# Layer-norm reciprocal standard deviation moved from a GpSimd power to a ScalarE square root and a VectorE reciprocal, with its semaphores and constants

A Trainium2 kernel in raw Bass, reviewed for correctness before it was run.

## The reference

~~~python
import math
import jax, jax.numpy as jnp
from jax import lax
import numpy as np
D_MODEL = 1024
BATCH = 1
SEQ = 1024
DEPTH = 2
CHUNK = 64
N_META = 16
DA_HEADS = 4
DA_HEAD_DIM = 64
DA_QK_W = DA_HEADS * 2 * DA_HEAD_DIM
DA_V_W = DA_HEADS * 2 * DA_HEAD_DIM
SW_HEADS = 8
SW_KV_HEADS = 2
SW_GROUP = SW_HEADS // SW_KV_HEADS
SW_HEAD_DIM = 64
SW_Q_W = SW_HEADS * SW_HEAD_DIM
SW_KV_W = SW_KV_HEADS * SW_HEAD_DIM
WINDOW = 128
WIN_CHUNKS = WINDOW // CHUNK
N_BUCKETS = 32
MAX_DISTANCE = 128
N_BIAS_HEADS = DA_HEADS + SW_HEADS
D_FF = ((8 * D_MODEL // 3 + 255) // 256) * 256
OFF_AK = DA_QK_W
OFF_AV = 2 * DA_QK_W
OFF_BQ = OFF_AV + DA_V_W
OFF_BK = OFF_BQ + SW_Q_W
OFF_BV = OFF_BK + SW_KV_W
OFF_GA = OFF_BV + SW_KV_W
OFF_GB = OFF_GA + D_MODEL
D_IN = OFF_GB + D_MODEL
ALPHA = (2 * DEPTH) ** 0.25
BETA = (8 * DEPTH) ** -0.25
LN_EPS = 1e-5
RMS_EPS = 1e-5
Q_BLOCK = 128
NEG_INF = -1e30
kernel_name = 'hybrid_diffattn_swa_sinks_streaming_encoder'
def layer_norm(x, g, b):
    xf = x.astype(jnp.float32)
    mu = jnp.mean(xf, -1, keepdims=True)
    var = jnp.mean(jnp.square(xf - mu), -1, keepdims=True)
    return ((xf - mu) * lax.rsqrt(var + LN_EPS) * g + b).astype(x.dtype)
def rel_bucket(rel):
    half = N_BUCKETS // 2
    max_exact = half // 2
    base = jnp.where(rel > 0, half, 0)
    n = jnp.abs(rel)
    nf = jnp.maximum(n, 1).astype(jnp.float32)
    large = max_exact + (jnp.log(nf / max_exact) / math.log(MAX_DISTANCE / max_exact)
                         * (half - max_exact)).astype(jnp.int32)
    large = jnp.minimum(large, half - 1)
    return base + jnp.where(n < max_exact, n, large)
def diff_attention(aq, ak, av, pos, chunk, table, lam, lam_init, subln_g):
    B, L = aq.shape[0], aq.shape[1]
    q = aq.reshape(B, L, DA_HEADS, 2, DA_HEAD_DIM) * (DA_HEAD_DIM ** -0.5)
    k = ak.reshape(B, L, DA_HEADS, 2, DA_HEAD_DIM)
    v = av.reshape(B, L, DA_HEADS, 2 * DA_HEAD_DIM)
    def attend(args):
        qb, qpos, qchunk = args
        s = jnp.einsum('bqhmd,bkhmd->bhmqk', qb, k).astype(jnp.float32)
        bias = table[rel_bucket(pos[None, :] - qpos[:, None])]
        s = s + jnp.transpose(bias, (2, 0, 1)).astype(jnp.float32)[None, :, None]
        visible = chunk[None, :] <= qchunk[:, None]
        s = jnp.where(visible, s, NEG_INF)
        p = jax.nn.softmax(s, axis=-1)
        a = p[:, :, 0] - lam * p[:, :, 1]
        return jnp.einsum('bhqk,bkhe->bqhe', a.astype(v.dtype), v)
    o_meta = attend((q[:, :N_META], pos[:N_META], chunk[:N_META]))
    nb = (L - N_META) // Q_BLOCK
    qr = q[:, N_META:].reshape(B, nb, Q_BLOCK, DA_HEADS, 2, DA_HEAD_DIM).swapaxes(0, 1)
    pr = pos[N_META:].reshape(nb, Q_BLOCK)
    cr = chunk[N_META:].reshape(nb, Q_BLOCK)
    o_real = lax.map(attend, (qr, pr, cr))
    o_real = o_real.swapaxes(0, 1).reshape(B, L - N_META, DA_HEADS, 2 * DA_HEAD_DIM)
    o = jnp.concatenate([o_meta, o_real], axis=1)
    of = o.astype(jnp.float32)
    of = of * lax.rsqrt(jnp.mean(jnp.square(of), -1, keepdims=True) + RMS_EPS)
    o = (of * subln_g * (1.0 - lam_init)).astype(av.dtype)
    return o.reshape(B, L, DA_V_W)
def head_bias(table, qpos, kpos):
    b = table[rel_bucket(kpos[:, None, :] - qpos[:, :, None])]
    n, qn, kn = b.shape[0], b.shape[1], b.shape[2]
    return jnp.transpose(b, (0, 3, 1, 2)).reshape(n, SW_KV_HEADS, SW_GROUP, qn, kn).astype(jnp.float32)
def gqa_sink_attend(q, k, v, bias, valid, sink):
    s = jnp.einsum('bnqkgd,bnskd->bnkgqs', q, k).astype(jnp.float32) + bias[None]
    s = jnp.where(valid[None, :, None, None], s, NEG_INF)
    sk = sink.astype(jnp.float32)[None, None, :, :, None, None]
    m = jnp.maximum(jnp.max(s, -1, keepdims=True), sk)
    p = jnp.exp(s - m)
    p = p / (jnp.sum(p, -1, keepdims=True) + jnp.exp(sk - m))
    return jnp.einsum('bnkgqs,bnskd->bnqkgd', p.astype(v.dtype), v)
def window_keys(kc, km):
    nc = kc.shape[1]
    kpad = jnp.concatenate([jnp.zeros_like(kc[:, :WIN_CHUNKS - 1]), kc], axis=1)
    wins = jnp.concatenate([kpad[:, w:w + nc] for w in range(WIN_CHUNKS)], axis=2)
    meta = jnp.broadcast_to(km[:, None], (kc.shape[0], nc) + km.shape[1:])
    return jnp.concatenate([meta, wins], axis=2)
def swa_sinks(bq, bk, bv, pos, table, sinks):
    B, L = bq.shape[0], bq.shape[1]
    q = bq.reshape(B, L, SW_KV_HEADS, SW_GROUP, SW_HEAD_DIM) * (SW_HEAD_DIM ** -0.5)
    k = bk.reshape(B, L, SW_KV_HEADS, SW_HEAD_DIM)
    v = bv.reshape(B, L, SW_KV_HEADS, SW_HEAD_DIM)
    sink = sinks.reshape(SW_KV_HEADS, SW_GROUP)
    pm = pos[:N_META][None]
    o_m = gqa_sink_attend(q[:, None, :N_META], k[:, None, :N_META], v[:, None, :N_META],
                          head_bias(table, pm, pm), jnp.ones((1, 1, N_META), bool), sink)
    nc = (L - N_META) // CHUNK
    qc = q[:, N_META:].reshape(B, nc, CHUNK, SW_KV_HEADS, SW_GROUP, SW_HEAD_DIM)
    kc = k[:, N_META:].reshape(B, nc, CHUNK, SW_KV_HEADS, SW_HEAD_DIM)
    vc = v[:, N_META:].reshape(B, nc, CHUNK, SW_KV_HEADS, SW_HEAD_DIM)
    kw = window_keys(kc, k[:, :N_META])
    vw = window_keys(vc, v[:, :N_META])
    qpos = pos[N_META:].reshape(nc, CHUNK)
    win_chunk = jnp.arange(nc)[:, None] - (WIN_CHUNKS - 1) + jnp.arange(WIN_CHUNKS)[None, :]
    win_pos = N_META + (win_chunk[:, :, None] * CHUNK + jnp.arange(CHUNK)[None, None, :]).reshape(nc, WIN_CHUNKS * CHUNK)
    kpos = jnp.concatenate([jnp.broadcast_to(pos[:N_META][None], (nc, N_META)), win_pos], axis=1)
    valid = jnp.concatenate([jnp.ones((nc, N_META), bool), jnp.repeat(win_chunk >= 0, CHUNK, axis=1)], axis=1)
    o_r = gqa_sink_attend(qc, kw, vw, head_bias(table, qpos, kpos), valid[:, None, :], sink)
    return jnp.concatenate([o_m.reshape(B, N_META, SW_Q_W), o_r.reshape(B, L - N_META, SW_Q_W)], axis=1)
def hybrid_layer(x, pos, chunk, rel_bias, w_in, lq1, lk1, lq2, lk2, subln_g, sinks,
                 w_pa, w_pb, w_out, ln1_g, ln1_b, w_ffn_in, w_ffn_out, ln2_g, ln2_b, lam_init):
    h = jnp.einsum('bld,de->ble', x, w_in)
    aq, ak, av, bq, bk, bv, ga, gb = jnp.split(
        h, [OFF_AK, OFF_AV, OFF_BQ, OFF_BK, OFF_BV, OFF_GA, OFF_GB], axis=-1)
    lam = (jnp.exp(jnp.sum(lq1.astype(jnp.float32) * lk1.astype(jnp.float32)))
           - jnp.exp(jnp.sum(lq2.astype(jnp.float32) * lk2.astype(jnp.float32))) + lam_init)
    ya = jnp.einsum('ble,ed->bld', diff_attention(aq, ak, av, pos, chunk, rel_bias[:, :DA_HEADS],
                                                  lam, lam_init, subln_g), w_pa)
    yb = jnp.einsum('ble,ed->bld', swa_sinks(bq, bk, bv, pos, rel_bias[:, DA_HEADS:], sinks), w_pb)
    merged = jax.nn.sigmoid(ga) * ya + jax.nn.sigmoid(gb) * yb
    mix = jnp.einsum('bld,de->ble', merged, w_out)
    x = layer_norm(ALPHA * x + mix, ln1_g, ln1_b)
    gu = jnp.einsum('bld,df->blf', x, w_ffn_in)
    g, u = jnp.split(gu, [D_FF], axis=-1)
    f = jnp.einsum('blf,fd->bld', jax.nn.silu(g) * u, w_ffn_out)
    return layer_norm(ALPHA * x + f, ln2_g, ln2_b)
def setup_inputs(seed: int = 0) -> dict:
    key = jax.random.key(seed)
    ks = jax.random.split(key, 24)
    def nrm(k, shape, scale):
        return jax.random.normal(k, shape, jnp.float32) * scale
    return {
        'x': nrm(ks[0], (BATCH, SEQ, D_MODEL), 1.0),
        'meta_tokens': nrm(ks[1], (N_META, D_MODEL), 1.0),
        'ln_in_g': 1.0 + nrm(ks[2], (D_MODEL,), 0.05),
        'ln_in_b': nrm(ks[3], (D_MODEL,), 0.05),
        'rel_bias': nrm(ks[4], (N_BUCKETS, N_BIAS_HEADS), 0.5),
        'w_in': nrm(ks[5], (DEPTH, D_MODEL, D_IN), D_MODEL ** -0.5),
        'lambda_q1': nrm(ks[6], (DEPTH, DA_HEAD_DIM), 0.1),
        'lambda_k1': nrm(ks[7], (DEPTH, DA_HEAD_DIM), 0.1),
        'lambda_q2': nrm(ks[8], (DEPTH, DA_HEAD_DIM), 0.1),
        'lambda_k2': nrm(ks[9], (DEPTH, DA_HEAD_DIM), 0.1),
        'subln_g': 1.0 + nrm(ks[10], (DEPTH, 2 * DA_HEAD_DIM), 0.05),
        'sinks': nrm(ks[11], (DEPTH, SW_HEADS), 0.5),
        'w_proj_a': nrm(ks[12], (DEPTH, DA_V_W, D_MODEL), BETA * DA_V_W ** -0.5),
        'w_proj_b': nrm(ks[13], (DEPTH, SW_Q_W, D_MODEL), BETA * SW_Q_W ** -0.5),
        'w_out': nrm(ks[14], (DEPTH, D_MODEL, D_MODEL), BETA * D_MODEL ** -0.5),
        'ln1_g': 1.0 + nrm(ks[15], (DEPTH, D_MODEL), 0.05),
        'ln1_b': nrm(ks[16], (DEPTH, D_MODEL), 0.05),
        'w_ffn_in': nrm(ks[17], (DEPTH, D_MODEL, 2 * D_FF), D_MODEL ** -0.5),
        'w_ffn_out': nrm(ks[18], (DEPTH, D_FF, D_MODEL), BETA * D_FF ** -0.5),
        'ln2_g': 1.0 + nrm(ks[19], (DEPTH, D_MODEL), 0.05),
        'ln2_b': nrm(ks[20], (DEPTH, D_MODEL), 0.05),
    }
def reference(x, meta_tokens, ln_in_g, ln_in_b, rel_bias, w_in, lambda_q1, lambda_k1,
              lambda_q2, lambda_k2, subln_g, sinks, w_proj_a, w_proj_b, w_out, ln1_g, ln1_b,
              w_ffn_in, w_ffn_out, ln2_g, ln2_b):
    B = x.shape[0]
    meta = jnp.broadcast_to(meta_tokens[None].astype(x.dtype), (B, N_META, D_MODEL))
    h = layer_norm(jnp.concatenate([meta, x], axis=1), ln_in_g, ln_in_b)
    L = h.shape[1]
    pos = jnp.arange(L, dtype=jnp.int32)
    chunk = jnp.where(pos < N_META, 0, 1 + (pos - N_META) // CHUNK)
    for l in range(DEPTH):
        lam_init = 0.8 - 0.6 * math.exp(-0.3 * l)
        h = hybrid_layer(h, pos, chunk, rel_bias, w_in[l], lambda_q1[l], lambda_k1[l],
                         lambda_q2[l], lambda_k2[l], subln_g[l], sinks[l], w_proj_a[l],
                         w_proj_b[l], w_out[l], ln1_g[l], ln1_b[l], w_ffn_in[l], w_ffn_out[l],
                         ln2_g[l], ln2_b[l], lam_init)
    return h[:, N_META:]
_drawn_inputs = setup_inputs
def setup_inputs(seed=0):
    import zlib
    import numpy as np
    out = dict(_drawn_inputs(seed))
    spreads = {}
    factors = {'meta_tokens': 2.742,
     'lambda_q1': 64.0,
     'lambda_k1': 8.0,
     'lambda_q2': 8.0,
     'lambda_k2': 8.0,
     'subln_g': 8.0,
     'sinks': 35.375}
    for name, (base, spread) in spreads.items():
        noise = np.random.default_rng([zlib.crc32(name.encode()), seed]).standard_normal(out[name].shape)
        drawn = base * np.exp(spread * noise) if base else spread * noise
        out[name] = __import__('jax').numpy.asarray(drawn.astype(out[name].dtype))
    for name, factor in factors.items():
        out[name] = (out[name] * factor).astype(out[name].dtype)
    return out
~~~

## The kernel before

This version passed the check below.

Parts that the change does not touch are left out, as marked.

~~~python
import math
import numpy as np
import concourse.bass as bass
from concourse import mybir
F32 = mybir.dt.float32
F32R = mybir.dt.float32r
ALU = mybir.AluOpType
ACT = mybir.ActivationFunctionType
P = 128
DEPTH = 2
D = 1024
KT = D // P
META = 16
SEQ = 1024
TOK = META + SEQ
CHUNK = 64
DA_HEADS, SW_HEADS, SW_KV = 4, 8, 2
HD = 64
D_FF = 2816
FT = D_FF // P
FGROUPS = (8, 8, 6)
ALPHA = (2 * DEPTH) ** 0.25
LN_EPS = 1e-5
RMS_EPS = 1e-5
NEG = -1e30
N_BUCKETS, MAX_DISTANCE = 32, 128
N_BIAS = DA_HEADS + SW_HEADS
CH = [(0, 348), (348, 346), (694, 346)]
NCH = len(CH)
CW = 348
V_SLABS = 7
DA_SLABS = 8
SW_SLABS = 3
M_SLABS = 3 * KT
O_SLABS = KT
S_DA = V_SLABS
S_SW = S_DA + DA_SLABS
S_M = S_SW + SW_SLABS
S_O = S_M + M_SLABS
S_F = S_O + O_SLABS
SLABS = S_F + sum(2 * n + KT for n in FGROUPS)
TILES = 1 + SEQ // P
Q0 = [0] + [META + P * t for t in range(TILES - 1)]
NQ = [META] + [P] * (TILES - 1)
HEADS = DA_HEADS + SW_HEADS // SW_KV
BOFF = TOK - 1
BW = TOK + P
WOFF, WW = 2 * P + META, 3 * P + META
DCOL = TOK - P
SWD, SWF, SWD1, SWN, SWW = 64, 192, 208, 336, 352
SWP = 64
PC_LAM, PC_SUB, PC_SINK, PC_G1, PC_B1, PC_G2, PC_B2 = 0, 1, 2, 10, 18, 26, 34
NPAR = 42
# ... lines 54 to 85 left out
G_DA, G_M = 3 * S_DA, 3 * S_M
G_O = G_M + 12 * KT
G_F = G_O + 3 * O_SLABS
GR = Groups(3 * SLABS + 3 * KT, range(G_DA, G_M))
# ... lines 90 to 112 left out
TRB = [0]
# ... lines 114 to 149 left out
def ln_steps():
    return [(c if c < NCH else None, c - 1 if c else None) for c in range(NCH + 1)]
def bucket_onehot():
    half, exact = N_BUCKETS // 2, N_BUCKETS // 4
# ... lines 154 to 159 left out
def build(nc, xT, wst, par, lnin, lamv, table, onehot, eye, outT):
    def sem(name):
        return nc.alloc_semaphore(name)
# ... lines 163 to 190 left out
    T, _ = place("T", [P, 2, TOK])
    swb, _ = place("swb", [P, 2, 2, SWW])
    acc, _ = place("acc", [P, TOK])
    scr, _ = place("scr", [P, 6 * CW])
    scr_at = top[0] - 4 * 6 * CW
    pr2, o = place("pr2", [P, 2, TOK], at=scr_at)
    assert o <= top[0]
    pr = [pr01[:, 0], pr01[:, 1], pr2[:, :]]
    ident, _ = place("ident", [P, P])
    ones, _ = place("ones", [P, P])
    parb, _ = place("parb", [P, DEPTH, NPAR])
    cur, _ = place("cur", [P, NPAR])
    lng, _ = place("lng", [P, 2 * KT])
    stat, _ = place("stat", [P, 3, 16])
    lams, _ = place("lams", [P, DEPTH, 2])
    cst, _ = place("cst", [P, CW])
    assert top[0] <= 229344, top[0]
    SQ, VAR, RSTD, HALF = 0, 4 * CW, 5 * CW, 3 * CW
    scb = [nc.alloc_psum_tensor(f"scores{m}", [P, 2 * 512], F32) for m in range(2)]
    bank = [scb[b // 2][:, 512 * (b % 2):512 * (b % 2) + 512] for b in range(4)]
    bank += [nc.alloc_psum_tensor(f"bank{i}", [P, 512], F32)[:, :] for i in range(4, 8)]
    TB, OB = bank[6], bank[7]
    turning = [bank[6], bank[5]]
    brows = nc.dram_tensor("brows", [N_BIAS, BW], F32, kind="Internal").ap()
    drep = nc.dram_tensor("drep", [DA_HEADS, P, BW], F32, kind="Internal").ap()
    wrep = nc.dram_tensor("wrep", [SW_HEADS, P, WW], F32, kind="Internal").ap()
    raw_landed = [sem("raw_landed0"), sem("raw_landed1")]
    whi_ready, wlo_ready, group_ready = sem("whi_ready"), sem("wlo_ready"), sem("group_ready")
    bank_free = [sem(f"bank_free{i}") for i in range(6)]
    vtr_ready, vtr_used = sem("vtr_ready"), sem("vtr_used")
    bias_landed = [sem("bias_landed0"), sem("bias_landed1")]
    sbias_landed = [sem("sbias_landed0"), sem("sbias_landed1")]
    scores_ready, scores_used, part_max, nmx_ready = (
        sem("scores_ready"), sem("scores_used"), sem("part_max"), sem("nmx_ready"))
    exp_ready, sink_exp, den_ready, recip_ready, coef_ready, a_ready = (
        sem("exp_ready"), sem("sink_exp"), sem("den_ready"), sem("recip_ready"), sem("coef_ready"),
        sem("a_ready"))
    tr_ready, tr_evac, av_ready, sq_o, ms_ready, rms_ready, o_ready = (
        sem("tr_ready"), sem("tr_evac"), sem("av_ready"), sem("sq_o"), sem("ms_ready"), sem("rms_ready"),
        sem("o_ready"))
    at_clear, pad_ready, cur_ready = sem("at_clear"), sem("pad_ready"), sem("cur_ready")
    ghi_ready, g_ready, merged = sem("ghi_ready"), sem("g_ready"), sem("merged")
    hhi_ready, h_ready, y_ready = sem("hhi_ready"), sem("h_ready"), sem("y_ready")
    acc_done, mean_ready, xc_ready, sq_ready, sq_summed, var_ready, rstd_ready = (
        sem("acc_done"), sem("mean_ready"), sem("xc_ready"), sem("sq_ready"), sem("sq_summed"), sem("var_ready"),
        sem("rstd_ready"))
    xn_ready, xf_ready, xhi_ready, x_ready = sem("xn_ready"), sem("xf_ready"), sem("xhi_ready"), sem("x_ready")
    in_landed, par_landed, brow_landed, rep_landed, out_landed = (
        sem("in_landed"), sem("par_landed"), sem("brow_landed"), sem("rep_landed"), sem("out_landed"))
    cst_ready, lam_sum, lam_exp, lam_ready, brow_psum, brow_ready, mask_ready = (
        sem("cst_ready"), sem("lam_sum"), sem("lam_exp"), sem("lam_ready"), sem("brow_psum"), sem("brow_ready"),
        sem("mask_ready"))
    pe_waits, dve_waits, pool_waits = sem("pe_waits"), sem("dve_waits"), sem("pool_waits")
    BACC = 1 + NCH * KT
    MACC = 1 + NCH * (KT - 1)
    block = nc.Block()
    block.__enter__()
    @block.sync
    def _(sp):
        for dst, src in ((ident, eye), (parb, par), (lng, lnin), (tab, table), (oh, onehot)):
            sp.dma_start(dst[:], src).then_inc(par_landed, 16)
        sp.dma_start(lamb[:], lamv.partition_broadcast(P)).then_inc(par_landed, 16)
        for c0, cw in CH:
            sp.dma_start(y[:, :, c0:c0 + cw], xT[:, :, c0:c0 + cw]).then_inc(in_landed, 16)
        sp.dma_start(wraw[:, 0], wst[0]).then_inc(raw_landed[0], 16)
# ... lines 256 to 275 left out
    def _(pe):
        X, G = (xhi, xlo), (ghi, glo)
        for primed in (group_ready, scores_ready, tr_ready):
            pe.sem_inc(primed, 1)
        def group(src, k0, nk, slot, c, g, tiles=None):
            _, b, uses = g
            c0, cw = CH[c]
            pe.wait_ge(bank_free[b], past(uses))
            hi, lo = src
            for k in range(k0, k0 + nk):
# ... lines 286 to 288 left out
                for n, (w, x) in enumerate(((whi, hi), (whi, lo), (wlo, hi))):
                    mm = pe.matmul(bank[b][:, 0:cw], w[:, slot, k], x[:, k, c0:c0 + cw],
                                   start=(k == k0 and n == 0), stop=(k == k0 + nk - 1 and n == 2))
            mm.then_inc(group_ready, 1)
        def layer_norm(n):
            def mean(c):
                c0, cw = CH[c]
                pe.wait_ge(acc_done, at_least(n * BACC + (MACC + c + 1)))
                if c:
                    pe.wait_ge(xc_ready, at_least(n * 24 + 8 * c))
                pe.matmul(OB[:, 0:cw], ones[:, :], acc[:, c0:c0 + cw], start=True, stop=True) \
                    .then_inc(mean_ready, 1)
            mean(0)
            for c, (_, cw) in enumerate(CH):
                for k in range(KT):
                    e = 8 * c + k
                    if k == KT - 1 and c + 1 < NCH:
                        mean(c + 1)
                    pe.wait_ge(sq_ready, at_least(n * 24 + (e + 1)))
                    if k == 0 and c:
                        pe.wait_ge(var_ready, at_least(n * 3 + c))
                    pe.matmul(TB[:, 0:cw], ones[:, :], scr[:, SQ + (e % 4) * CW:SQ + (e % 4) * CW + cw],
                              start=(k == 0), stop=(k == KT - 1)).then_inc(sq_summed, 1)
        def scores(L, hh, i, reg):
            q0, nq, qp = Q0[i], NQ[i], hh % 2
            t = tile(L, hh, i, reg)
            kp = qp if is_da(hh) else 0
            for m in range(2):
                rows = slice(HD * m, HD * m + HD)
                q = Q[rows, qp, q0:q0 + nq]
                if t.c or m:
                    pe.wait_ge(scores_used, past(t * 2 + (m - 1)))
                    if i == 0:
# ... lines 322 to 350 left out
        def transposes(L, st, n, reg):
# ... lines 352 to 355 left out
            else:
                pe.wait_ge(exp_ready, at_least(t * 2 + 2))
            if not is_da(hh) and i >= 2:
                pe.wait_ge(pad_ready, at_least(Lin(1, [(L, 1)])))
            for b0 in range(0, len(bl), 4):
# ... lines 361 to 405 left out
                        if c == 0:
                            pe.wait_ge(wlo_ready, at_least(slabn(L, s, 4, reg) + 1))
                        group(X, 0, KT, s % 2, c, fill_group(L, hh, so, c, reg))
                if n >= 1:
                    out_transpose(L, st, n - 1, reg)
                if 0 <= n < len(st):
                    values(L, st, n, reg)
        pe.wait_ge(par_landed, 96)
        for j, (c0, cw) in enumerate(((0, 512), (512, 512), (1024, BW - 1024))):
            mm = pe.matmul(bank[j][0:N_BIAS, 0:cw], tab[:, :], oh[:, c0:c0 + cw], start=True, stop=True)
        mm.then_inc(brow_psum, 1)
        pe.wait_ge(brow_ready, 1)
        pe.wait_ge(cst_ready, 2)
        layer_norm(Lin(0))
        with pe.Fori(0, DEPTH) as L:
            for s in range(V_SLABS):
                pe.wait_ge(wlo_ready, at_least(slabn(L, s) + 1))
                for c in range(NCH):
                    group(X, 0, KT, s % 2, c, GR.at(L, 3 * s + c), Lin(0, [(L, 48)]) if s == 0 else None)
                if 1 <= s <= 5:
                    v = s - 1
                    for c in range(NCH):
                        _, b, uses = GR.at(L, 3 * v + c)
                        pe.wait_ge(bank_free[b], past(uses + 1))
                    for b in range(3):
# ... lines 431 to 447 left out
            with pe.Fori(0, KT // 2) as m:
                for r in range(2):
                    for gate in range(2):
                        s = S_M + 3 * r + gate
                        pe.wait_ge(wlo_ready, at_least(slabn(L, s, 6, m) + 1))
                        for c in range(NCH):
                            group(X, 0, KT, s % 2, c, GR.at(L, G_M + 12 * r + 3 * gate + c, 24, m))
                    s = S_M + 3 * r + 2
                    pe.wait_ge(wlo_ready, at_least(slabn(L, s, 6, m) + 1))
                    for c in range(NCH):
                        if r == 0:
                            pe.wait_ge(g_ready, at_least(Lin(8 * c + 8, [(L, 48)])))
                        for ab in range(2):
                            group(G, 4 * ab, 4, s % 2, c, GR.at(L, G_M + 12 * r + 6 + 2 * c + ab, 24, m))
            with pe.Fori(0, O_SLABS // 2) as m:
                for r in range(2):
                    pe.wait_ge(wlo_ready, at_least(slabn(L, S_O + r, 2, m) + 1))
                    for c in range(NCH):
                        if r == 0:
                            pe.wait_ge(g_ready, at_least(Lin(24 + 8 * c + 8, [(L, 48)])))
# ... lines 468 to 470 left out
            for n in FGROUPS:
                with pe.Fori(0, n) as t:
                    for r in range(2):
                        pe.wait_ge(wlo_ready, at_least(slabn(L, s + r, 2, t) + 1))
                        for c in range(NCH):
                            group(X, 0, KT, (s + r) % 2, c, GR.at(L, g + 3 * r + c, 6, t),
                                  Lin(24, [(L, 48)]) if hs == 0 and r == 0 else None)
                s, g, hs = s + 2 * n, g + 6 * n, hs + n
                pe.wait_ge(h_ready, past(Lin(3 * hs, [(L, 3 * FT)])))
                pe.sem_inc(pe_waits, 1)
                with pe.Fori(0, KT // 2) as m:
                    for r in range(2):
                        pe.wait_ge(wlo_ready, at_least(slabn(L, s + r, 2, m) + 1))
                        for c in range(NCH):
                            group(G, 0, n, (s + r) % 2, c, GR.at(L, g + 3 * r + c, 6, m))
                s, g = s + KT, g + 3 * KT
            layer_norm(Lin(2, [(L, 2)]))
    @block.scalar
    def _(act):
# ... lines 490 to 496 left out
        def evac(g, dst, c, func=ACT.Copy, scale=1.0):
            count, b, _ = g
            act.wait_ge(group_ready, past(count + 1))
            act.activation(dst, bank[b][:, 0:CH[c][1]], func, scale=scale).then_inc(bank_free[b], 1)
        def layer_norm(n, gb, k0):
            for c, d in ln_steps():
                if c is not None:
                    c0, cw = CH[c]
                    for k in range(KT):
                        e = 8 * c + k
                        act.wait_ge(xc_ready, at_least(n * 24 + (e + 1)))
                        if e >= 4:
                            act.wait_ge(sq_summed, at_least(n * 24 + (e - 3)))
                        act.activation(scr[:, SQ + (e % 4) * CW:SQ + (e % 4) * CW + cw], y[:, k, c0:c0 + cw],
                                       ACT.Square).then_inc(sq_ready, 1)
                if d is not None:
                    c0, cw = CH[d]
                    for k in range(KT):
                        act.wait_ge(xf_ready, at_least(n * 24 + (8 * d + k + 1)))
                        act.activation(xhi[:, k, c0:c0 + cw], y[:, k, c0:c0 + cw], ACT.Copy).then_inc(xhi_ready, 1)
        def load_bias(buf, h):
            for p0, c0, c1 in ((0, 0, TOK - CHUNK), (CHUNK, TOK - CHUNK, TOK)):
                src = bass.AP(tensor=drep.tensor, offset=h * (P * BW) + (p0 * (BW - 1) + BOFF - DCOL + c0),
                              ap=[[BW - 1, P - p0], [1, c1 - c0]])
                act.dma_start(T[p0:P, buf, c0:c1], src).then_inc(bias_landed[buf], 16)
        def load_window_bias(j):
            for p0, p1, c0, w, d0 in ((0, CHUNK, 0, CHUNK, -CHUNK),
                                      (0, P, SWD, CHUNK, 0), (CHUNK, P, SWD + CHUNK, CHUNK, CHUNK),
                                      (0, P, SWF, META, -(META + P)),
                                      (0, P, SWD1, CHUNK, 0), (CHUNK, P, SWD1 + CHUNK, CHUNK, CHUNK),
# ... lines 527 to 530 left out
        def exps(L, hh, i, reg):
# ... lines 532 to 534 left out
            for m in range(2):
                nmx = stat[0:nq, par, 2 + m:3 + m]
                act.activation(pr[par][0:nq, m, c0:c1], pr[par][0:nq, m, c0:c1], ACT.Exp, bias=nmx,
                               accum_out=stat[0:nq, par, 4 + m:5 + m]).then_inc(exp_ready, 1)
            if not is_da(hh):
                act.activation(stat[0:nq, par, 6:8], stat[0:nq, par, 6:8], ACT.Exp).then_inc(sink_exp, 1)
        def attention(L, hhs, reg):
            st = steps(hhs)
            for n in range(-2, len(st) + 1):
                if n + 2 < len(st) and st[n + 2][1] == 0:
                    hh = st[n + 2][0]
                    act.wait_ge(scores_used, past(tile(L, hh, 0, reg) * 2))
                    if is_da(hh):
                        load_bias((hh + 1) % 2, reg * 2 + 1 if hh == 0 else reg * (-2) + 2)
                    elif hh < HEADS - 1:
                        load_window_bias(hh + 1 - DA_HEADS)
                if n >= 1 and is_da(st[n - 1][0]):
                    hh, i = st[n - 1]
                    par, nq = ppar(hh, i), NQ[i]
# ... lines 554 to 583 left out
                if 0 <= n < len(st):
                    hh, i = st[n]
                    for so, c in fill(hh, i):
                        s, nxt = fill_slab(hh) + so, hh + 1
                        g = fill_group(L, hh, so, c, reg)
                        c0, cw = CH[c]
                        if c == 0:
                            next_hi(L, s, g, 4, reg)
                            act.wait_ge(scores_ready, past(tile(L, hh, 0, reg) * 2))
                        evac(g, (Q, K)[so][:, nxt % 2, c0:c0 + cw], c, scale=(0.125, 1.0)[so])
        for primed in (*bank_free, tr_evac):
            act.sem_inc(primed, 1)
        act.wait_ge(lam_sum, 2 * DEPTH)
        act.activation(lams[:, :, :], lams[:, :, :], ACT.Exp).then_inc(lam_exp, 1)
        split_hi(Lin(0), 0, 16)
        act.wait_ge(mask_ready, 2)
        act.wait_ge(rep_landed, 16 * N_BIAS)
        load_bias(0, 0)
        act.wait_ge(cst_ready, 2)
        act.wait_ge(par_landed, 96)
        layer_norm(Lin(0), lng, 0)
        with act.Fori(0, DEPTH) as L:
            act.wait_ge(scores_used, past(Lin(0, [(L, 2 * HEADS * TILES)])))
            load_window_bias(0)
            for s in range(V_SLABS):
                next_hi(L, s, GR.at(L, 3 * s))
                for c in range(NCH):
                    c0, cw = CH[c]
                    g = GR.at(L, 3 * s + c)
                    if s < 5:
                        if c == 0 and s:
                            act.wait_ge(vtr_ready, at_least(Lin(3 * s, [(L, 15)])))
                        evac(g, pr[0][:, 0, c0:c0 + cw], c)
# ... lines 617 to 622 left out
            with act.Fori(0, KT // 2) as m:
                for r in range(2):
                    for gate in range(2):
                        s, g = S_M + 3 * r + gate, G_M + 12 * r + 3 * gate
                        next_hi(L, s, GR.at(L, g, 24, m), 6, m)
                        act.wait_ge(merged, past(Lin(3 * r, [(L, 24), (m, 6)])))
                        for c, (c0, cw) in enumerate(CH):
                            evac(GR.at(L, g + c, 24, m), scr[:, HALF * gate + c0:HALF * gate + c0 + cw], c, ACT.Sigmoid)
                    next_hi(L, S_M + 3 * r + 2, GR.at(L, G_M + 12 * r + 6, 24, m), 6, m)
            with act.Fori(0, O_SLABS // 2) as m:
# ... lines 633 to 636 left out
            for n in FGROUPS:
                with act.Fori(0, n) as t:
                    next_hi(L, s, GR.at(L, g, 6, t), 2, t)
                    act.wait_ge(hhi_ready, past(Lin(3 * hs, [(L, 3 * FT), (t, 3)])))
                    for c, (c0, cw) in enumerate(CH):
                        evac(GR.at(L, g + c, 6, t), scr[:, c0:c0 + cw], c, ACT.Silu)
                    next_hi(L, s + 1, GR.at(L, g + 3, 6, t), 2, t)
                s, g, hs = s + 2 * n, g + 6 * n, hs + n
# ... lines 645 to 649 left out
    @block.vector
    def _(dve):
        def layer_norm(n, gb, k0):
            for c, d in ln_steps():
                if c is not None:
                    c0, cw = CH[c]
                    dve.wait_ge(mean_ready, at_least(n * 3 + (c + 1)))
                    for k in range(KT):
                        dve.tensor_tensor(y[:, k, c0:c0 + cw], y[:, k, c0:c0 + cw], OB[:, 0:cw], ALU.subtract) \
                            .then_inc(xc_ready, 1)
                if d is not None:
                    c0, cw = CH[d]
                    dve.wait_ge(sq_summed, at_least(n * 24 + 8 * (d + 1)))
                    dve.tensor_scalar(scr[:, VAR:VAR + cw], TB[:, 0:cw], LN_EPS, None, ALU.add).then_inc(var_ready, 1)
                    rstd = scr[:, RSTD:RSTD + cw]
                    dve.wait_ge(rstd_ready, at_least(n * 3 + (d + 1)))
                    dve.wait_ge(sq_ready, at_least(n * 24 + (8 * d + 8)))
                    for k in range(KT):
                        dve.scalar_tensor_tensor(out=y[:, k, c0:c0 + cw], in0=y[:, k, c0:c0 + cw],
                                                 scalar=gb[:, k0 + k:k0 + k + 1], in1=rstd, op0=ALU.mult,
                                                 op1=ALU.mult).then_inc(xn_ready, 1)
                    for k in range(KT):
                        dve.wait_ge(xn_ready, at_least(n * 24 + (8 * d + k + 1)))
                        dve.tensor_scalar(y[:, k, c0:c0 + cw], y[:, k, c0:c0 + cw],
                                          gb[:, k0 + KT + k:k0 + KT + k + 1], None, ALU.add).then_inc(xf_ready, 1)
        def output(L, st, n, reg):
            hh, i = st[n]
            t, par, nq = tile(L, hh, i, reg), ppar(hh, i), NQ[i]
# ... lines 678 to 689 left out
        def combine(L, hh, i, reg):
# ... lines 691 to 695 left out
            if not is_da(hh):
                s = sw_tile(L, hh, i)
                dve.wait_ge(sink_exp, at_least(s + 1))
                dve.tensor_tensor(st(4, 6), st(4, 6), st(6, 8), ALU.add).then_inc(den_ready, 1)
                dve.wait_ge(den_ready, at_least(s + 1))
            dve.reciprocal(st(8, 10), st(4, 6)).then_inc(recip_ready, 1)
            dve.wait_ge(recip_ready, at_least(t + 1))
            if is_da(hh):
# ... lines 704 to 707 left out
                dve.scalar_tensor_tensor(out=p[0], in0=p[1], scalar=st(9, 10), in1=p[0], op0=ALU.mult,
                                         op1=ALU.add).then_inc(a_ready, 1)
        def score_tile(L, st, n, reg):
            hh, i = st[n]
            t, par, nq, q0 = tile(L, hh, i, reg), ppar(hh, i), NQ[i], Q0[i]
            dve.wait_ge(tr_ready, past(p_transposed(L, st, n - 3, reg) + batches(*st[n - 3]) if n >= 3
                                       else transposed(L, *st[0], reg)))
            if i == 0 and is_da(hh):
                dve.wait_ge(bias_landed[hh], at_least(Lin(32, [(L, 64), (reg, 32)])))
            elif i == 0:
                dve.wait_ge(sbias_landed[hh % 2], at_least(Lin(112 * ((hh - DA_HEADS) // 2 + 1), [(L, 224)])))
            for m in range(2):
                dve.wait_ge(scores_ready, past(t * 2 + (m + 1)))
                dve.sem_inc(dve_waits, 1)
                if is_da(hh):
                    w, b0 = q0 + nq, DCOL - q0
                    bias = lambda a, b: T[0:nq, hh % 2, b0 + a:b0 + b]
                    first = min(w, 1024)
                    last = w <= 1024
                    mx = stat[0:nq, par, m:m + 1]
                    ins = dve.tensor_tensor_reduce(pr[par][0:nq, m, 0:first], scb[m][0:nq, 0:first], bias(0, first),
                                                   1.0, -3.0e38, ALU.add, ALU.max,
                                                   mx if last else stat[0:nq, par, 14 + m:15 + m])
                    if not last:
# ... lines 732 to 737 left out
                        ins = dve.tensor_tensor_reduce(pr[par][0:nq, m, first:w],
                                                       bank[4][0:nq, META * m:META * m + w - first],
                                                       bias(first, w), 1.0, stat[0:nq, par, 14 + m:15 + m],
                                                       ALU.add, ALU.max, mx)
                else:
                    sink = PC_SINK + hh - DA_HEADS + 4 * m
                    c0, c1 = p_cols(hh, i)
                    b0 = SWD1 if i == 1 else c0 - SWP
                    ins = dve.tensor_tensor_reduce(pr[par][0:nq, m, c0:c1], scb[m][0:nq, c0 - SWP:c1 - SWP],
                                                   swb[0:nq, hh % 2, m, b0:b0 + c1 - c0], 1.0,
                                                   cur[0:nq, sink:sink + 1], ALU.add, ALU.max,
                                                   stat[0:nq, par, m:m + 1])
                ins.then_inc(scores_used, 1)
# ... lines 751 to 755 left out
        def attention(L, hhs, reg):
            st = steps(hhs)
            for n in range(-2, len(st) + 1):
                if 0 <= n + 1 < len(st) and is_da(st[n + 1][0]):
                    combine(L, *st[n + 1], reg)
                if n >= 1:
                    output(L, st, n - 1, reg)
                if 0 <= n < len(st) and not is_da(st[n][0]):
                    combine(L, *st[n], reg)
                if n + 2 < len(st):
                    score_tile(L, st, n + 2, reg)
        for primed in (hhi_ready, scores_used, o_ready, vtr_used):
            dve.sem_inc(primed, 1)
        dve.memset(ones[:, :], 1.0 / D).then_inc(cst_ready, 1)
        dve.memset(cst[:, :], -0.5).then_inc(cst_ready, 1)
        dve.wait_ge(par_landed, 96)
        for l in range(DEPTH):
            for a in range(2):
                dve.tensor_tensor_reduce(lamj[:, :], lamb[:, l, 2 * a, :], lamb[:, l, 2 * a + 1, :], 1.0, 0.0,
                                         ALU.mult, ALU.add, lams[:, l, a:a + 1]).then_inc(lam_sum, 1)
                dve.wait_ge(lam_sum, 2 * l + a + 1)
        dve.wait_ge(lam_exp, 1)
        for l in range(DEPTH):
            lam_init = 0.8 - 0.6 * math.exp(-0.3 * l)
            dve.tensor_tensor(parb[:, l, PC_LAM:PC_LAM + 1], lams[:, l, 1:2], lams[:, l, 0:1], ALU.subtract) \
                .then_inc(lam_ready, 1)
            dve.wait_ge(lam_ready, 3 * l + 1)
            dve.tensor_scalar(parb[:, l, PC_LAM:PC_LAM + 1], parb[:, l, PC_LAM:PC_LAM + 1], -lam_init, None,
                              ALU.add).then_inc(lam_ready, 1)
            dve.tensor_scalar(parb[:, l, PC_SUB:PC_SUB + 1], parb[:, l, PC_SUB:PC_SUB + 1], 1.0 - lam_init, None,
                              ALU.mult).then_inc(lam_ready, 1)
# ... lines 787 to 791 left out
        with dve.Fori(0, DEPTH) as L:
# ... lines 793 to 808 left out
            dve.wait_ge(tr_evac, past(transposed(L, HEADS, 0)))
            for c, (c0, cw) in enumerate(CH):
                for k in range(KT):
                    dve.tensor_copy(ghi[:, k, c0:c0 + cw], y[:, k, c0:c0 + cw]).then_inc(ghi_ready, 1)
# ... lines 813 to 816 left out
            with dve.Fori(0, KT // 2) as m:
                for r in range(2):
                    for c, (c0, cw) in enumerate(CH):
                        for ab in range(2):
                            _, gb, gu = GR.at(L, G_M + 12 * r + 3 * ab + c, 24, m)
                            dve.wait_ge(bank_free[gb], past(gu + 1))
                            count, b, _ = GR.at(L, G_M + 12 * r + 6 + 2 * c + ab, 24, m)
                            dve.wait_ge(group_ready, past(count + 1))
                            gate = scr[:, HALF * ab + c0:HALF * ab + c0 + cw]
                            dve.tensor_tensor(gate, gate, bank[b][:, 0:cw], ALU.mult).then_inc(bank_free[b], 1)
            dve.wait_ge(group_ready, past(GR.at(L, G_O)[0]))
# ... lines 828 to 833 left out
            with dve.Fori(0, O_SLABS // 2) as m:
                for r in range(2):
                    for c, (c0, cw) in enumerate(CH):
# ... lines 837 to 840 left out
                        dve.scalar_tensor_tensor(out=yk, in0=hk.bitcast(F32), scalar=ALPHA, in1=bank[b][:, 0:cw],
                                                 op0=ALU.mult, op1=ALU.add).then_inc(bank_free[b], 1)
                        dve.wait_ge(bank_free[b], past(uses + 1))
                        dve.scalar_tensor_tensor(out=yk, in0=lk.bitcast(F32), scalar=ALPHA, in1=yk, op0=ALU.mult,
                                                 op1=ALU.add).then_inc(y_ready, 1)
            layer_norm(Lin(1, [(L, 2)]), cur, PC_G1)
            s, g, hs = S_F, G_F, 0
            for n in FGROUPS:
                with dve.Fori(0, n) as t:
                    dve.wait_ge(h_ready, past(Lin(3 * hs, [(L, 3 * FT), (t, 3)])))
                    for c, (c0, cw) in enumerate(CH):
                        _, gb, gu = GR.at(L, g + c, 6, t)
                        dve.wait_ge(bank_free[gb], past(gu + 1))
                        count, b, uses = GR.at(L, g + 3 + c, 6, t)
                        hf = scr[:, HALF + c0:HALF + c0 + cw]
                        dve.wait_ge(group_ready, past(count + 1))
                        dve.tensor_tensor(hf, scr[:, c0:c0 + cw], bank[b][:, 0:cw], ALU.mult).then_inc(bank_free[b], 1)
                        dve.wait_ge(bank_free[b], past(uses + 1))
                        dve.tensor_copy(ghi[:, bass.ds(t, 1), c0:c0 + cw].rearrange("p a q -> p (a q)"), hf) \
                            .then_inc(hhi_ready, 1)
                s, g, hs = s + 2 * n, g + 6 * n, hs + n
                with dve.Fori(0, KT // 2) as m:
                    for r in range(2):
                        for c, (c0, cw) in enumerate(CH):
                            count, b, _ = GR.at(L, g + 3 * r + c, 6, m)
                            yk = y[:, bass.ds(m * 2 + r, 1), c0:c0 + cw].rearrange("p a q -> p (a q)")
                            dve.wait_ge(group_ready, past(count + 1))
                            dve.scalar_tensor_tensor(out=yk, in0=yk, scalar=ALPHA if hs == n else 1.0,
                                                     in1=bank[b][:, 0:cw], op0=ALU.mult,
                                                     op1=ALU.add).then_inc(bank_free[b], 1)
                s, g = s + KT, g + 3 * KT
            layer_norm(Lin(2, [(L, 2)]), cur, PC_G2)
    @block.gpsimd
    def _(pool):
# ... lines 875 to 879 left out
            split_lo(slabn(L, s + 1, per, reg), (s + 1) % 2)
        def clear_acc(n):
            if n.t:
                pool.wait_ge(mean_ready, at_least(n * 3))
                pool.sem_inc(pool_waits, 1)
            pool.memset(acc[:, :], 0.0).then_inc(acc_done, 1)
        def add_y(n, src, e, c, per=0, reg=None):
            c0, cw = CH[c]
            prev = n * BACC + (1 + e)
            pool.wait_ge(acc_done, at_least(Lin(prev.c, prev.t + tuple(term(reg, per)))))
            pool.tensor_tensor(acc[:, c0:c0 + cw], acc[:, c0:c0 + cw], src, ALU.add).then_inc(acc_done, 1)
        def layer_norm(n):
            def rstd(d):
                cw = CH[d][1]
                pool.wait_ge(var_ready, at_least(n * 3 + (d + 1)))
                pool.tensor_tensor(scr[:, RSTD:RSTD + cw], scr[:, VAR:VAR + cw], cst[:, 0:cw], ALU.pow) \
                    .then_inc(rstd_ready, 1)
            rstd(0)
            for d, (c0, cw) in enumerate(CH):
                for k in range(KT):
                    pool.wait_ge(xhi_ready, at_least(n * 24 + (8 * d + k + 1)))
                    pool.tensor_tensor(xlo[:, k, c0:c0 + cw], y[:, k, c0:c0 + cw],
                                       xhi[:, k, c0:c0 + cw].bitcast(F32), ALU.subtract).then_inc(x_ready, 1)
                    if k == 3 and d + 1 < NCH:
                        rstd(d + 1)
        def attention(L, hhs, reg):
            st = steps(hhs)
            for n in range(-2, len(st) + 1):
                if n >= 1 and is_da(st[n - 1][0]):
                    hh, i = st[n - 1]
                    par, nq, d = ppar(hh, i), NQ[i], da_tile(L, hh, i, reg)
                    pool.wait_ge(sq_o, at_least(d + 1))
                    pool.sem_inc(pool_waits, 1)
                    pool.tensor_scalar(stat[0:nq, par, 11:12], stat[0:nq, par, 10:11], 1.0 / P, RMS_EPS, ALU.mult,
                                       ALU.add).then_inc(ms_ready, 1)
                    pool.wait_ge(ms_ready, at_least(d + 1))
                    pool.tensor_tensor(stat[0:nq, par, 12:13], stat[0:nq, par, 11:12], cst[0:nq, 0:1], ALU.pow) \
                        .then_inc(rms_ready, 1)
                if 0 <= n < len(st):
                    hh, i = st[n]
                    for so, c in fill(hh, i):
                        if c == 0:
                            next_lo(L, fill_slab(hh) + so, 4, reg)
        for primed in (merged, h_ready):
            pool.sem_inc(primed, 1)
        pool.memset(T[:, :, TOK - CHUNK:TOK], NEG).then_inc(mask_ready, 1)
        pool.memset(swb[:, :, :, :], NEG).then_inc(mask_ready, 1)
        pool.wait_ge(cst_ready, 2)
        clear_acc(Lin(0))
        split_lo(Lin(0), 0)
        for k in range(KT):
            for c, (c0, cw) in enumerate(CH):
                if k == 0:
                    pool.wait_ge(in_landed, 16 * NCH)
                add_y(Lin(0), y[:, k, c0:c0 + cw], 3 * k + c, c)
        layer_norm(Lin(0))
        pool.wait_ge(lam_ready, 3 * DEPTH)
        with pool.Fori(0, DEPTH) as L:
            pool.tensor_copy(cur[:, :], parb[:, bass.ds(L, 1), :].rearrange("p a n -> p (a n)")).then_inc(cur_ready, 1)
            for s in range(V_SLABS):
# ... lines 940 to 950 left out
            with pool.Fori(0, KT // 2) as m:
                for r in range(2):
                    for j in range(3):
                        next_lo(L, S_M + 3 * r + j, 6, m)
                    for c, (c0, cw) in enumerate(CH):
                        for ab in range(2):
                            _, b, uses = GR.at(L, G_M + 12 * r + 6 + 2 * c + ab, 24, m)
                            pool.wait_ge(bank_free[b], past(uses + 1))
                        yk = y[:, bass.ds(m * 2 + r, 1), c0:c0 + cw].rearrange("p a q -> p (a q)")
                        pool.tensor_tensor(yk, scr[:, c0:c0 + cw], scr[:, HALF + c0:HALF + c0 + cw],
                                           ALU.add).then_inc(merged, 1)
            for c, (c0, cw) in enumerate(CH):
                for k in range(KT):
                    pool.wait_ge(ghi_ready, at_least(Lin(24 + 8 * c + k + 1, [(L, 48)])))
# ... lines 965 to 967 left out
            with pool.Fori(0, O_SLABS // 2) as m:
                for r in range(2):
                    next_lo(L, S_O + r, 2, m)
                    for c, (c0, cw) in enumerate(CH):
                        pool.wait_ge(y_ready, at_least(Lin(3 * r + c + 1, [(L, 24), (m, 6)])))
                        yk = y[:, bass.ds(m * 2 + r, 1), c0:c0 + cw].rearrange("p a q -> p (a q)")
# ... lines 974 to 977 left out
            for n in FGROUPS:
                with pool.Fori(0, n) as t:
                    next_lo(L, s, 2, t)
                    next_lo(L, s + 1, 2, t)
                    for c, (c0, cw) in enumerate(CH):
                        pool.wait_ge(hhi_ready, past(Lin(3 * hs + c + 1, [(L, 3 * FT), (t, 3)])))
                        gh, gl = (z[:, bass.ds(t, 1), c0:c0 + cw].rearrange("p a q -> p (a q)") for z in (ghi, glo))
# ... lines 985 to 1032 left out
def kernel(x, meta_tokens, ln_in_g, ln_in_b, rel_bias, w_in, lambda_q1, lambda_k1, lambda_q2, lambda_k2,
# ... lines 1034 to 1056 left out
    aps = {k: nc.dram_tensor(k, v.shape, mybir.dt.from_np(v.dtype), kind="ExternalInput").ap()
           for k, v in arrays.items()}
    outT = nc.dram_tensor("outT", (P, KT, SEQ), F32, kind="ExternalOutput").ap()
# ... lines 1060 to 1064 left out
~~~

## The change

The change takes the layer-norm power `(var + eps) ** -0.5` off GpSimd. ScalarE now reads the summed squares straight from PSUM, applies `Sqrt` with the epsilon as bias, and VectorE takes the reciprocal. This removes the GpSimd power from each chunk, and leaves GpSimd only the low-half subtraction. The constant tile shrinks to two columns: the -0.5 still used by the attention RMS norm, and LN_EPS.

~~~diff
--- before.py
+++ after.py
@@ -202,11 +202,11 @@
     cur, _ = place("cur", [P, NPAR])
     lng, _ = place("lng", [P, 2 * KT])
     stat, _ = place("stat", [P, 3, 16])
     lams, _ = place("lams", [P, DEPTH, 2])
-    cst, _ = place("cst", [P, CW])
+    cst, _ = place("cst", [P, 2])
     assert top[0] <= 229344, top[0]
-    SQ, VAR, RSTD, HALF = 0, 4 * CW, 5 * CW, 3 * CW
+    SQ, STD, RSTD, HALF = 0, 4 * CW, 5 * CW, 3 * CW
     scb = [nc.alloc_psum_tensor(f"scores{m}", [P, 2 * 512], F32) for m in range(2)]
     bank = [scb[b // 2][:, 512 * (b % 2):512 * (b % 2) + 512] for b in range(4)]
     bank += [nc.alloc_psum_tensor(f"bank{i}", [P, 512], F32)[:, :] for i in range(4, 8)]
     TB, OB = bank[6], bank[7]
@@ -230,10 +230,10 @@
         sem("o_ready"))
     at_clear, pad_ready, cur_ready = sem("at_clear"), sem("pad_ready"), sem("cur_ready")
     ghi_ready, g_ready, merged = sem("ghi_ready"), sem("g_ready"), sem("merged")
     hhi_ready, h_ready, y_ready = sem("hhi_ready"), sem("h_ready"), sem("y_ready")
-    acc_done, mean_ready, xc_ready, sq_ready, sq_summed, var_ready, rstd_ready = (
-        sem("acc_done"), sem("mean_ready"), sem("xc_ready"), sem("sq_ready"), sem("sq_summed"), sem("var_ready"),
+    acc_done, mean_ready, xc_ready, sq_ready, sq_summed, std_ready, rstd_ready = (
+        sem("acc_done"), sem("mean_ready"), sem("xc_ready"), sem("sq_ready"), sem("sq_summed"), sem("std_ready"),
         sem("rstd_ready"))
     xn_ready, xf_ready, xhi_ready, x_ready = sem("xn_ready"), sem("xf_ready"), sem("xhi_ready"), sem("x_ready")
     in_landed, par_landed, brow_landed, rep_landed, out_landed = (
         sem("in_landed"), sem("par_landed"), sem("brow_landed"), sem("rep_landed"), sem("out_landed"))
@@ -305,9 +305,9 @@
                     if k == KT - 1 and c + 1 < NCH:
                         mean(c + 1)
                     pe.wait_ge(sq_ready, at_least(n * 24 + (e + 1)))
                     if k == 0 and c:
-                        pe.wait_ge(var_ready, at_least(n * 3 + c))
+                        pe.wait_ge(std_ready, at_least(n * 3 + c))
                     pe.matmul(TB[:, 0:cw], ones[:, :], scr[:, SQ + (e % 4) * CW:SQ + (e % 4) * CW + cw],
                               start=(k == 0), stop=(k == KT - 1)).then_inc(sq_summed, 1)
         def scores(L, hh, i, reg):
             q0, nq, qp = Q0[i], NQ[i], hh % 2
@@ -414,9 +414,9 @@
         for j, (c0, cw) in enumerate(((0, 512), (512, 512), (1024, BW - 1024))):
             mm = pe.matmul(bank[j][0:N_BIAS, 0:cw], tab[:, :], oh[:, c0:c0 + cw], start=True, stop=True)
         mm.then_inc(brow_psum, 1)
         pe.wait_ge(brow_ready, 1)
-        pe.wait_ge(cst_ready, 2)
+        pe.wait_ge(cst_ready, 3)
         layer_norm(Lin(0))
         with pe.Fori(0, DEPTH) as L:
             for s in range(V_SLABS):
                 pe.wait_ge(wlo_ready, at_least(slabn(L, s) + 1))
@@ -510,8 +510,13 @@
                         act.activation(scr[:, SQ + (e % 4) * CW:SQ + (e % 4) * CW + cw], y[:, k, c0:c0 + cw],
                                        ACT.Square).then_inc(sq_ready, 1)
                 if d is not None:
                     c0, cw = CH[d]
+                    act.wait_ge(sq_summed, at_least(n * 24 + 8 * (d + 1)))
+                    if d:
+                        act.wait_ge(rstd_ready, at_least(n * 3 + d))
+                    act.activation(scr[:, STD:STD + cw], TB[:, 0:cw], ACT.Sqrt, bias=cst[:, 1:2]) \
+                        .then_inc(std_ready, 1)
                     for k in range(KT):
                         act.wait_ge(xf_ready, at_least(n * 24 + (8 * d + k + 1)))
                         act.activation(xhi[:, k, c0:c0 + cw], y[:, k, c0:c0 + cw], ACT.Copy).then_inc(xhi_ready, 1)
         def load_bias(buf, h):
@@ -598,9 +603,9 @@
         split_hi(Lin(0), 0, 16)
         act.wait_ge(mask_ready, 2)
         act.wait_ge(rep_landed, 16 * N_BIAS)
         load_bias(0, 0)
-        act.wait_ge(cst_ready, 2)
+        act.wait_ge(cst_ready, 3)
         act.wait_ge(par_landed, 96)
         layer_norm(Lin(0), lng, 0)
         with act.Fori(0, DEPTH) as L:
             act.wait_ge(scores_used, past(Lin(0, [(L, 2 * HEADS * TILES)])))
@@ -658,11 +663,11 @@
                         dve.tensor_tensor(y[:, k, c0:c0 + cw], y[:, k, c0:c0 + cw], OB[:, 0:cw], ALU.subtract) \
                             .then_inc(xc_ready, 1)
                 if d is not None:
                     c0, cw = CH[d]
-                    dve.wait_ge(sq_summed, at_least(n * 24 + 8 * (d + 1)))
-                    dve.tensor_scalar(scr[:, VAR:VAR + cw], TB[:, 0:cw], LN_EPS, None, ALU.add).then_inc(var_ready, 1)
+                    dve.wait_ge(std_ready, at_least(n * 3 + (d + 1)))
                     rstd = scr[:, RSTD:RSTD + cw]
+                    dve.reciprocal(rstd, scr[:, STD:STD + cw]).then_inc(rstd_ready, 1)
                     dve.wait_ge(rstd_ready, at_least(n * 3 + (d + 1)))
                     dve.wait_ge(sq_ready, at_least(n * 24 + (8 * d + 8)))
                     for k in range(KT):
                         dve.scalar_tensor_tensor(out=y[:, k, c0:c0 + cw], in0=y[:, k, c0:c0 + cw],
@@ -766,9 +771,10 @@
                     score_tile(L, st, n + 2, reg)
         for primed in (hhi_ready, scores_used, o_ready, vtr_used):
             dve.sem_inc(primed, 1)
         dve.memset(ones[:, :], 1.0 / D).then_inc(cst_ready, 1)
-        dve.memset(cst[:, :], -0.5).then_inc(cst_ready, 1)
+        dve.memset(cst[:, 0:1], -0.5).then_inc(cst_ready, 1)
+        dve.memset(cst[:, 1:2], LN_EPS).then_inc(cst_ready, 1)
         dve.wait_ge(par_landed, 96)
         for l in range(DEPTH):
             for a in range(2):
                 dve.tensor_tensor_reduce(lamj[:, :], lamb[:, l, 2 * a, :], lamb[:, l, 2 * a + 1, :], 1.0, 0.0,
@@ -888,21 +894,13 @@
             prev = n * BACC + (1 + e)
             pool.wait_ge(acc_done, at_least(Lin(prev.c, prev.t + tuple(term(reg, per)))))
             pool.tensor_tensor(acc[:, c0:c0 + cw], acc[:, c0:c0 + cw], src, ALU.add).then_inc(acc_done, 1)
         def layer_norm(n):
-            def rstd(d):
-                cw = CH[d][1]
-                pool.wait_ge(var_ready, at_least(n * 3 + (d + 1)))
-                pool.tensor_tensor(scr[:, RSTD:RSTD + cw], scr[:, VAR:VAR + cw], cst[:, 0:cw], ALU.pow) \
-                    .then_inc(rstd_ready, 1)
-            rstd(0)
             for d, (c0, cw) in enumerate(CH):
                 for k in range(KT):
                     pool.wait_ge(xhi_ready, at_least(n * 24 + (8 * d + k + 1)))
                     pool.tensor_tensor(xlo[:, k, c0:c0 + cw], y[:, k, c0:c0 + cw],
                                        xhi[:, k, c0:c0 + cw].bitcast(F32), ALU.subtract).then_inc(x_ready, 1)
-                    if k == 3 and d + 1 < NCH:
-                        rstd(d + 1)
         def attention(L, hhs, reg):
             st = steps(hhs)
             for n in range(-2, len(st) + 1):
                 if n >= 1 and is_da(st[n - 1][0]):
@@ -923,9 +921,9 @@
         for primed in (merged, h_ready):
             pool.sem_inc(primed, 1)
         pool.memset(T[:, :, TOK - CHUNK:TOK], NEG).then_inc(mask_ready, 1)
         pool.memset(swb[:, :, :, :], NEG).then_inc(mask_ready, 1)
-        pool.wait_ge(cst_ready, 2)
+        pool.wait_ge(cst_ready, 3)
         clear_acc(Lin(0))
         split_lo(Lin(0), 0)
         for k in range(KT):
             for c, (c0, cw) in enumerate(CH):
~~~

## The check

The check is the build for the chip, then a run in the instruction-level simulator with its race detector on. The run must end, and the outputs must be finite and agree with the reference within bounds. The ways it can end:

A. it passes
B. a data race: two accesses to the same memory (SBUF, PSUM or DRAM) that nothing orders, a PSUM bank conflict among them
C. a semaphore race: a wait that different increments can meet, or an increment or clear that is not ordered with a wait and can change what the wait sees
D. deadlock or hang: instructions wait on each other for ever, whether the build finds the cycle, the simulator stops, or the run times out
E. NaN or inf turns up in an output or on the way
F. wrong values: finite, but they differ from the reference by more than the check allows
G. a read of memory that was never written or still holds another tile's data, or an access out of bounds
H. the build refuses the kernel: no space, an operand or instruction that the hardware rules do not allow, or a check of the builder such as low-precision accumulation
I. the chip stops the program with an error

## The review, before the run

**Order of the new producer in ScalarE's stream (least trusted place).** `ln_steps()` gives (0,None), (1,0), (2,1), (None,2). In each step ScalarE first issues all eight squares of chunk `c`. Only then, under `if d is not None`, does it issue the `ACT.Sqrt` of chunk `d = c - 1` that increments `std_ready`. In the old code VectorE drained TB, and its stream never waits on the squares of the next chunk before doing so.

The squares use a ring of four slots, `SQ + (e % 4) * CW`, guarded by `if e >= 4: act.wait_ge(sq_summed, at_least(n * 24 + (e - 3)))`. Take n = 0:

- Step 0: squares e = 0..7 need at most `sq_summed` >= 4. PE supplies these without any wait on `std_ready`, because `k == 0 and c` is false for c = 0. PE also issues `mean(1)` before matmul e = 7. `sq_summed` reaches 8.
- Step 1: squares e = 8..11 need `sq_summed` >= 5..8 and can run. VectorE has subtracted chunk 1 after `mean_ready` 2, so `xc_ready` is 16.
- Square e = 12 needs `sq_summed` >= 9. The ninth increment belongs to PE's matmul e = 8 (c = 1, k = 0).
- That matmul stands behind `pe.wait_ge(std_ready, at_least(n * 3 + c))`, which is `std_ready` >= 1.
- The first `std_ready` increment is the Sqrt for d = 0. It sits in ScalarE's program after squares 8..15.

ScalarE therefore waits at e = 12 for PE, and PE waits at e = 8 for ScalarE. Neither `sq_summed` nor `std_ready` is in any priming list (`group_ready, scores_ready, tr_ready`; `*bank_free, tr_evac`; `hhi_ready, scores_used, o_ready, vtr_used`; `merged, h_ready`). No other visible instruction increments them. ScalarE issues in program order; the Trainium skill's PSUM page calls its queue strict FIFO, so the Sqrt cannot overtake the blocked square.

VectorE stops at `dve.wait_ge(std_ready, 1)` in its step 1, and GpSimd stops at `xhi_ready` >= 1. The cycle closes in the input layer norm, before the depth loop. A ring of eight slots, or the Sqrt issued before square e = 12, would break it.

**TB hand-over.** The PE wait itself is needed: chunk 1's first matmul starts a new group in the bank that Sqrt reads. The dependency is correct; its place in ScalarE's order is not.

**STD and RSTD reuse.** Sqrt of chunk d >= 1 waits `rstd_ready` >= 3n + d, so the previous reciprocal has read STD. RSTD is overwritten by VectorE after its own multiplies read it. `xf_ready` waits for d - 1, which ScalarE passes before the next Sqrt, also confirm those reads are done. Across norms, the reciprocal of d = 2 finished before that norm's `xf_ready`. Safe.

**Write then read on VectorE.** The reciprocal increments `rstd_ready`, and VectorE waits on it before the multiplies. One increment per chunk, three per norm, matches `n * 3 + (d + 1)`.

**Constants.** Three memsets now increment `cst_ready`; PE, ScalarE and GpSimd all wait for 3. The remaining visible read is `cst[0:nq, 0:1]`, still -0.5. The bias reads column 1, which was written before the wait passes. The [P, 2] tile lies inside its space.

**GpSimd.** With the power removed, it no longer reads `scr` in the norm, and no visible reader of `VAR` or `var_ready` remains.

**Hardware rules.** ScalarE may read PSUM and take a [P, 1] bias. VectorE's reciprocal is SBUF to SBUF in fp32. Nothing here should be refused at build.

**Numerics.** 1/sqrt(ss/D + eps) is the same function, since `ones` holds 1/D. The skill's activation page lists measured Sqrt error at up to 58 ULP in [1,2), small enough for a layer norm. NaN is not expected.

**Races.** The prologue before the stall changes only the `cst` tile, its memsets and the `cst_ready` count; the two columns are disjoint and their readers wait for 3, so no new unordered pair appears before the engines stop.

Chances: A 2%, B 1%, C 1%, D 94%, E 0%, F 1%, G 0%, H 1%, I 0%.

Forecast: D.

## The result

The version deadlocked.

~~~text
DeadlockException: Deadlock detected!
simulate(): machine quiescent with 47 timeline(s) still parked — deadlock:
  core 0 I-12199: parked on SemWait { wait: SyncWait { sync_type: semaphore, id: 152, ant_name: Some("xhi_ready"), wait_mode: sem_ge_imm, wait_value: Some(1), wait_reg: None }, receive_overhead_ns: 35 }
  core 0 I-12201: parked on DeviceAcquire { device: Engine { engine: Pool, component: WAIT_STAGE }, role: OTHER, parts: DeviceParts { mask: 65535, mode: 0 } }
  core 0 I-12203: parked on DeviceAcquire { device: Engine { engine: Pool, component: WAIT_STAGE }, role: OTHER, parts: DeviceParts { mask: 65535, mode: 0 } }
  core 0 I-12205: parked on DeviceAcquire { device: Engine { engine: Pool, component: WAIT_STAGE }, role: OTHER, parts: DeviceParts { mask: 65535, mode: 0 } }
  core 0 I-12207: parked on DeviceAcquire { device: Engine { engine: Pool, component: WAIT_STAGE }, role: OTHER, parts: DeviceParts { mask: 65535, mode: 0 } }
  core 0 I-12209: parked on DeviceAcquire { device: Engine { engine: Pool, component: WAIT_STAGE }, role: OTHER, parts: DeviceParts { mask: 65535, mode: 0 } }
  core 0 I-12211: parked on DeviceAcquire { device: Engine { engine: Pool, component: WAIT_STAGE }, role: OTHER, parts: DeviceParts { mask: 65535, mode: 0 } }
  core 0 I-12213: parked on DeviceAcquire { device: Engine { engine: Pool, component: WAIT_STAGE }, role: OTHER, parts: DeviceParts { mask: 65535, mode: 0 } }
  core 0 I-12215: parked on DeviceAcquire { device: Engine { engine: Pool, component: WAIT_STAGE }, role: OTHER, parts: DeviceParts { mask: 65535, mode: 0 } }
  core 0 I-12223: parked on DeviceAcquire { device: Engine { engine: Pool, component: ISSUE_QUEUE }, role: OTHER, parts: DeviceParts { mask: 65535, mode: 0 } }
  core 0 I-13416: parked on SemWait { wait: SyncWait { sync_type: semaphore, id: 103, ant_name: Some("wlo_ready"), wait_mode: sem_ge_reg, wait_value: None, wait_reg: Some("SP_tmp_121") }, receive_overhead_ns: 0 }
  core 0 I-177: parked on DeviceAcquire { device: Engine { engine: PE, component: WAIT_STAGE }, role: OTHER, parts: DeviceParts { mask: 65535, mode: 0 } }
  core 0 I-177: parked on SemWait { wait: SyncWait { sync_type: semaphore, id: 148, ant_name: Some("std_ready"), wait_mode: sem_ge_imm, wait_value: Some(1), wait_reg: None }, receive_overhead_ns: 29 }
  core 0 I-179: parked on DeviceAcquire { device: Engine { engine: PE, component: WAIT_STAGE }, role: OTHER, parts: DeviceParts { mask: 65535, mode: 0 } }
  core 0 I-181: parked on DeviceAcquire { device: E
~~~

## The repair

A later version passed the same check. Against the failing version:

~~~diff
--- before.py
+++ after.py
@@ -503,25 +503,25 @@
                 if c is not None:
                     c0, cw = CH[c]
                     for k in range(KT):
                         e = 8 * c + k
                         act.wait_ge(xc_ready, at_least(n * 24 + (e + 1)))
                         if e >= 4:
                             act.wait_ge(sq_summed, at_least(n * 24 + (e - 3)))
                         act.activation(scr[:, SQ + (e % 4) * CW:SQ + (e % 4) * CW + cw], y[:, k, c0:c0 + cw],
                                        ACT.Square).then_inc(sq_ready, 1)
+                    act.wait_ge(sq_summed, at_least(n * 24 + 8 * (c + 1)))
+                    if c:
+                        act.wait_ge(rstd_ready, at_least(n * 3 + c))
+                    act.activation(scr[:, STD:STD + cw], TB[:, 0:cw], ACT.Sqrt, bias=cst[:, 1:2]) \
+                        .then_inc(std_ready, 1)
                 if d is not None:
                     c0, cw = CH[d]
-                    act.wait_ge(sq_summed, at_least(n * 24 + 8 * (d + 1)))
-                    if d:
-                        act.wait_ge(rstd_ready, at_least(n * 3 + d))
-                    act.activation(scr[:, STD:STD + cw], TB[:, 0:cw], ACT.Sqrt, bias=cst[:, 1:2]) \
-                        .then_inc(std_ready, 1)
                     for k in range(KT):
                         act.wait_ge(xf_ready, at_least(n * 24 + (8 * d + k + 1)))
                         act.activation(xhi[:, k, c0:c0 + cw], y[:, k, c0:c0 + cw], ACT.Copy).then_inc(xhi_ready, 1)
         def load_bias(buf, h):
             for p0, c0, c1 in ((0, 0, TOK - CHUNK), (CHUNK, TOK - CHUNK, TOK)):
                 src = bass.AP(tensor=drep.tensor, offset=h * (P * BW) + (p0 * (BW - 1) + BOFF - DCOL + c0),
                               ap=[[BW - 1, P - p0], [1, c1 - c0]])
                 act.dma_start(T[p0:P, buf, c0:c1], src).then_inc(bias_landed[buf], 16)
         def load_window_bias(j):
~~~

## Why

**The lines.** ScalarE's new code puts the square root under `if d is not None:`, as `act.activation(scr[:, STD:STD + cw], TB[:, 0:cw], ACT.Sqrt, bias=cst[:, 1:2])` with `.then_inc(std_ready, 1)`. With `d = c - 1`, the Sqrt for chunk d (d = 0 or 1) follows all eight squares of chunk d + 1 in ScalarE's program. PE's wait changed from `var_ready` to `pe.wait_ge(std_ready, at_least(n * 3 + c))`, and it guards the first sum matmul of that same chunk d + 1.

**Code order in the input layer norm (n = 0).**

- ScalarE: squares e = 0..7, squares e = 8..15, then Sqrt for chunk 0, the first increment of `std_ready`.
- PE: sum matmuls e = 0..7 with `mean(1)` before e = 7, then the wait `std_ready` >= 1, then matmul e = 8, which makes `sq_summed` 9.

**Arithmetic.** Four square slots give the wait `at_least(n * 24 + (e - 3))`. Squares 8..11 need `sq_summed` 5..8, and matmuls 0..7 supply that. Square 12 needs 9. So ScalarE's square 12 waits for PE's matmul 8. That matmul waits for ScalarE's Sqrt, which stands behind square 12. No visible priming list contains either semaphore, and no other visible line increments them.

**The message.** Instruction I-177 is parked on `std_ready` with `wait_value: Some(1)`; that record names no engine, but the other I-177 record names PE. The printed PE wait has the value 1 only for n = 0 and c = 1, where `k == 0`, which is matmul e = 8. The Pool record, `xhi_ready` >= 1, follows: the first xhi copy stands after the Sqrt in ScalarE's program. The engine that holds a register wait on `wlo_ready` is shown by `SP_tmp_121` alone. Its lines are left out, and it reads as a consequence.

**Why the version before ran.** VectorE drained TB and incremented `var_ready`. Its stream had no wait on the next chunk's squares before that drain, so PE's wait could be met while ScalarE stood at square 12.

**The repair.** It moves the Sqrt and its two waits into the `c` branch, right after chunk c's own squares.

- Chunk 0's Sqrt now needs only `sq_summed` 8, and matmul 7 gives that with no wait on `std_ready`.
- PE then issues matmul 8, and square 12 can go on.
- For c = 1 the Sqrt waits for `rstd_ready` >= 1. VectorE's reciprocal of chunk 0 gives this after the chunk 1 subtraction, which needs only `mean(1)`.
- For c = 2 the Sqrt waits for `rstd_ready` >= 2, from chunk 1's reciprocal. That needs `std_ready` 2 and the chunk 2 subtraction, whose `mean(2)` PE issues before matmul 15.

This is a cure. PE's wait, which keeps a new group out of TB until the Sqrt has read it, is unchanged. So are the four slots and the STD guard, whose index is only renamed from d to c. Every line of the repair belongs to the move. The cst tile, the `cst_ready` counts of 3, the reciprocal and the GpSimd deletion are untouched and take no part in the fault.

**Not settled.** The printed message is cut off before any ScalarE record, so the park at square 12 comes from counting. `at_least` is in left-out lines.

## On a chip

Yes, the same hang would be expected on a chip: the cycle lies in the program order and semaphore waits of the two engines, and no timing can open it. This rests on the code and on the Trainium skill's page on debugging hangs, which names an unsatisfiable set of semaphore waits as a usual cause. No chip run is shown.

## The review in hindsight

The review was right in letter and in cause. The deciding step was to write ScalarE's stream and PE's stream as ordered lists and put a number on the ring guard: "Square e = 12 needs `sq_summed` >= 9", set against the matmul standing behind `std_ready` >= 1. It also checked the priming lists, which closed the last way out, and it placed the stall in the input norm. The tool's `std_ready` >= 1 and `xhi_ready` >= 1 agree with that.

There are two small flaws. The suggestion "A ring of eight slots" holds for the order of waits, but `scr` is `[P, 6 * CW]`, with four square slots, STD and RSTD, so eight would also need more space; the review did not say so. VectorE's stop was put in code marks as `dve.wait_ge(std_ready, 1)`, which is the evaluated value and not a printed line. The review's other remedy, the Sqrt ahead of square 12, is what the passing version does by placing it after square 7.

## What to carry to other kernels

When the evacuation of a PSUM bank moves to another engine, list that engine's whole program order and ask what it must wait for before it reaches the evacuation. A step-skewed loop such as `ln_steps()` can be harmless on one engine and a deadlock on another that also feeds the same ring. Put real numbers into the ring guard and into the bank-reuse wait for the first two chunks. If the ring has fewer slots than a chunk has items, the evacuation of one chunk must not stand behind all items of the next while the consumer's first matmul of that next chunk waits on the evacuation.
